# A change to a kernel

A Trainium2 kernel in raw Bass. Each change is traced through the code before it is run; then its result is given, and at the end why.

## The inputs

From the reference program:

~~~python
D_MODEL = 1024
BATCH = 1
SEQ = 512
DEPTH = 1
HEAD_DIM = 64
SWA_HEADS = 8
SWA_KV_HEADS = 2
SWA_WINDOW = 128
DSA_HEADS = 8
DSA_KV_RANK = 128
IDX_HEADS = 8
IDX_DIM = 64
IDX_TOPK_MAX = 256
DSA_QBLOCK = 128
REL_BUCKETS = 32
REL_MAX_DIST = 128
N_SELF_HEADS = SWA_HEADS + DSA_HEADS
MEM_LEN = 256
MEM_HEADS = 4
MEM_HEAD_DIM = D_MODEL // MEM_HEADS
D_FF = 4 * D_MODEL
DN_ALPHA = (2.0 * DEPTH) ** 0.25
DN_BETA = (8.0 * DEPTH) ** -0.25
LN_EPS = 1e-5
NEG_INF = -1e30
IN_SPLITS = (SWA_HEADS * HEAD_DIM,
             SWA_KV_HEADS * HEAD_DIM,
             SWA_KV_HEADS * HEAD_DIM,
             DSA_HEADS * HEAD_DIM,
             DSA_KV_RANK,
             IDX_HEADS * IDX_DIM,
             IDX_DIM,
             IDX_HEADS)
D_IN = sum(IN_SPLITS)
MIX_WIDTH = (SWA_HEADS + DSA_HEADS) * HEAD_DIM
DEPTH_2 = 2
NUM_MIXERS = 4
RMS_EPS = 1e-6
ROPE_THETA = 500000.0
ATTN_BLOCK = 128
SSM_D_INNER = 2 * D_MODEL
SSM_HEAD_DIM = 64
SSM_D_STATE = 128
SSM_N_GROUPS = 8
def setup_inputs(seed=0):
    out = dict(first_inputs(seed))
    for name, value in second_inputs(seed + 1).items():
        if name != "x":
            out[name + "_2"] = value
    return out
def setup_inputs(seed=0):
    import zlib
    import numpy as np
    out = dict(_drawn_inputs(seed))
    spreads = {}
    factors = {'ln_emb_b': 3.269,
     'b_in': 5.532,
     'swa_sinks': 8.0,
     'dsa_kv_norm_g': 7.299,
     'idx_k_ln_g': 5.038,
     'idx_k_ln_b': 8.0,
     'b_o': 4.535,
     'ln1_b': 3.667,
     'xa_bq': 8.0,
     'xa_bkv': 7.695,
     'xa_bo': 4.431,
     'ln2_b': 3.874,
     'b_up': 7.208,
     'b_down': 5.194,
     'ln3_b': 3.869,
     'final_norm_w_2': 2.852,
     'ssm_conv_b_2': 2.93,
     'ssm_D_2': 6.553,
     'ssm_norm_w_2': 3.889,
     'mla_q_norm_w_2': 8.0,
     'mla_kv_norm_w_2': 8.0}
    for name, (base, spread) in spreads.items():
        noise = np.random.default_rng([zlib.crc32(name.encode()), seed]).standard_normal(out[name].shape)
        drawn = base * np.exp(spread * noise) if base else spread * noise
        out[name] = __import__('jax').numpy.asarray(drawn.astype(out[name].dtype))
    for name, factor in factors.items():
        out[name] = (out[name] * factor).astype(out[name].dtype)
    return out
~~~

## The kernel

This version passes the check below. Parts that the changes do not touch are left out, as marked.

~~~python
import concourse.bass as bass
from concourse import mybir
from contextlib import ExitStack
from collections import deque
import numpy as np
F32 = mybir.dt.float32
F32R = mybir.dt.float32r
ACT = mybir.ActivationFunctionType
ALU = mybir.AluOpType
AX = mybir.AxisListType.X
T, D = 512, 1024
ALPHA = 2.0 ** 0.25
EPS1, EPS2 = 1e-5, 1e-6
NEG = -1e30
GONE = -3e38
UNIT = 2048
NRAW, NSPL = 3, 2
# ... lines 18 to 78 left out
    def mla_out(quarter):
        for m in range(2):
            full("mo", 4, 512, lambda I, r=512 * quarter, o=512 * m: _slab(I["mla_out_w_2"][0][r:r + 512], ar(o, o + 512)))
# ... lines 82 to 127 left out
def constants():
# ... lines 129 to 133 left out
    causal = np.where(i[None, :] <= i[:, None], 0, NEG).astype(f)
# ... lines 135 to 155 left out
    def wait_ge(self, sem, n):
        if self.passed.get(sem.name, 0) < n:
            self.passed[sem.name] = n
            self.engine.wait_ge(sem, n)
class Order:
    def __init__(self, pools):
        self.steps = []
        self.count = {}
        self.base = {}
        self.free = {name: deque((i, ()) for i in range(n)) for name, n in pools.items()}
        self.place = {}
    def add(self, step, signals, slots):
        assert (step, None) not in self.base, step
        self.base[step, None] = True
        for sem, n in signals.items():
            self.base[step, sem] = self.count.get(sem, 0)
            self.count[sem] = self.count.get(sem, 0) + n
            self.base[step, sem, "end"] = self.count[sem]
        for what, key, how in slots:
# ... lines 175 to 177 left out
            else:
                i, _, pool = self.place[key]
                after = tuple((sem, self.base[step, sem] + n if n else self.count[sem]) for sem, n in how)
                self.free[pool].append((i, after))
        self.steps.append(step)
    def value(self, sem, step, i=None):
        return self.base[step, sem] + i if i else self.base[step, sem, "end"]
def program(nc, xT, memT, wall, cols, rows, cst, hot, table, wuk, wuv, out, scr):
    ctx = ExitStack()
    with ctx:
        sems = {}
        def S(name):
            if name not in sems:
                sems[name] = ctx.enter_context(nc.semaphore(name))
            return sems[name]
        order = Order({"ps": 8, "tmp": 4, "LGS": 2, "LGB": 2, "QL": 2, "mx": 3, "XDT": 2, "XDE": 2, "BTK": 2,
                       "CBM": 2, "STT": 3, "GY": 1, "PM": 2, "PMT": 2, "mm": 4})
        def on(sem, *step, i=None):
# ... lines 196 to 202 stand in the diff
            for s in shape[1:]:
                n *= s
            off = top[0] if at is None else at
            if at is None:
                top[0] += (n + 31) // 32 * 32
            assert off + n <= 229344, (name, off + n)
            return nc.alloc_sbuf_tensor_at(name, shape, dt, offset=off)
# ... lines 210 to 216 left out
        BH = sb("BH", [128, 8, T], F32R)
        BL = sb("BL", [128, 8, T], F32R)
# ... lines 219 to 222 left out
        KT = sb("KT", [128, 5 * 128])
        ident, tri, stri, causal, flip = (KT[:, 128 * i:128 * i + 128] for i in range(5))
# ... lines 225 to 308 left out
        QCL = sb("QCL", [128, 5, T], F32R)
        KR = sb("KR", [128, T], at=stat_at + 2048)
        QC = sb("QC", [128, 5, T], at=top[0])
        QN = [sb(f"QN{i}", [128, 2, T]) for i in range(2)]
# ... lines 313 to 319 stand in the diff
        pools = {"ps": banks, "tmp": tmps, "LGS": LGS, "LGB": LGB, "QL": QLS, "mx": mxs, "XDT": XDT, "XDE": XDE,
                 "BTK": BTK, "CBM": CBM, "STT": STT, "GY": [GY], "PM": PM, "PMT": PMT, "mm": mms}
        def slot(*key):
            i, _, pool = order.place[key]
            return pools[pool][i]
        def taken(e, *key):
            for sem, n in order.place[key][1]:
                e.wait_ge(S(sem), n)
            return slot(*key)
        def f32(ap):
            return ap.bitcast(F32)
        colat = {}
        o = 0
        for name, n, _ in column_list():
# ... lines 334 to 339 left out
        for name, n, _ in row_list():
# ... lines 341 to 347 left out
        for _, w in units:
# ... lines 349 to 351 left out
        for i, (key, _) in enumerate(units):
# ... lines 353 to 357 left out
        DRAIN = {"wk": "a_km", "iq": "a_win", "cbik": "a_win", "qa": "a_win", "kv": "a_win", "qb": "a_win",
# ... lines 359 to 376 left out
        def pj_slots(u, m, j, part):
            key, K, tiles, mode, _ = info[u]
            signals, slots = {}, []
# ... lines 380 to 387 left out
            if key in ("cq", "uq"):
# ... lines 389 to 393 left out
                else:
                    sem = {"cq": "a_qc", "uq": "a_qn"}[key]
                    signals[sem] = 1
                    slots.append(("close", bank, [(sem, 0)]))
                return signals, slots
            sem = DRAIN[key]
# ... lines 400 to 415 left out
            slots.append(("close", bank, [(sem, at)]))
# ... lines 417 to 419 left out
        def squares(e, j, q):
            ks = (2 * q, 2 * q + 1)
            signals = {"a_sq": sum(k < 8 for k in ks), "p_sq": sum(k >= 2 for k in ks)}
# ... lines 423 to 435 left out
        LOWS = ((0, 1), (2, 3, 4), (5, 6, 7))
        def normed(e, j, q):
# ... lines 438 to 442 left out
            signals, slots = {"d_n": len(ks), "a_xh": len(ks), "d_xl": len(LOWS[q])}, []
# ... lines 444 to 453 left out
        def one(signal_n, key, pool, sem, at=0):
            return signal_n, [("open", key, pool), ("close", key, [(sem, at)])]
# ... lines 456 to 481 left out
        def scan0(g, c):
            slots = [("open", ("ga", g, c), "ps"), ("open", ("XDT", g, c), "XDT")]
            signals = {"p_ga": 1, "d_xd": 1, "p_cb": 1, "d_cb": 1, "d_es": 1}
# ... lines 485 to 493 left out
        def scan1(g, c):
            slots, signals = [], {"p_y": 1}
            if c == 0:
                slots += [("open", ("y", g, a), "ps") for a in range(2)]
            if c < 3:
                slots += [("open", ("st", g, c), "ps"), ("open", ("STT", g, c), "STT")]
                signals.update(p_st=1, d_st=2 if c else 1)
                slots += [("close", ("BTK", g, c), [("p_st", 0)]), ("close", ("XDE", g, c), [("p_st", 0)]),
                          ("close", ("st", g, c), [("d_st", 0)])]
                if c:
                    slots.append(("close", ("STT", g, c - 1), [("d_st", 0), ("p_y", 0)]))
            else:
                slots.append(("close", ("STT", g, 2), [("p_y", 0)]))
            slots.append(("close", ("XDT", g, c), [("p_y", 0)]))
            return signals, slots
        def latent(k0):
            k1 = {0: 3, 3: 5}[k0]
            slots = [("open", ("lv", k0), "ps")]
            for k in range(k0, k1):
                slots += [("open", ("ls", k), "tmp"), ("close", ("ls", k), [("p_lt", k - k0 + 1)])]
# ... lines 514 to 536 stand in the diff
            return signals, slots + [("close", k, s) for k, s in keys_sems]
        SPEC = {
            "mem": lambda i: ({"a_mh": 1, "d_ml": 1}, []),
            "split": lambda u: ({"a_hi": 1, low[u]: 1}, []),
# ... lines 541 to 617 left out
        def emit(kind, *a):
            order.add((kind, *a), *SPEC[kind](*a))
# ... lines 620 to 626 left out
        def project(key, tiles, K, meta=None):
            u = at[0]
            assert units[u][0] == key, (units[u], key)
            info[u] = (key, K, tiles, "all", meta)
            for m in range(tiles):
                emit("pj", u, m, None, 0)
                if K == 8:
                    yield
                    emit("pj", u, m, None, 1)
                yield
            unit_done()
# ... lines 638 to 666 left out
        def run(*gens):
            for g in gens:
                for _ in g:
                    pass
        def chain(*gens):
            for g in gens:
                yield from g
        def weave(main, side, ratio=1.0):
            due, on_ = 0.0, True
            for _ in main:
                due += ratio
                while due >= 1 and on_:
                    due -= 1
                    on_ = next(side, "end") != "end"
            run(side)
# ... lines 682 to 725 left out
        for _ in range(4):
# ... lines 727 to 749 left out
        main = chain(project("qa", 2, 8, 6), project("qa", 2, 8, 8), project("kv", 2, 8), project("qb", 2, 8, 12),
                     project("qb", 2, 8, 14))
# ... lines 752 to 760 left out
        for _ in range(6):
# ... lines 762 to 824 left out
        def zipped(gens):
            gens = list(gens)
            live = []
# ... lines 828 to 886 left out
        for g in range(1, 8):
            main = group_in(g)
# ... lines 889 to 904 left out
        weave(project("cq", 2, 8), emits("lt", 0), 0.9)
        def gate_in(p):
            yield from project("mz", 2, 8, p)
            emit("zs", p)
        def pair_in(p):
            yield from project("uq", 3, 3, p)
            u = at[0]
            info[u] = ("ukv", 2, 4, "all", p)
            emit("kn", p)
            yield
            for j in (0, 2):
# ... lines 916 to 952 stand in the diff
        def span(j):
            return ALL if j is None else HALF[j]
        def last_part(u, m, j):
            return ("pj", u, m, j, 1 if info[u][1] == 8 else 0)
        def unit_end(u):
            if units[u][0] == "wv":
                return "p_mv", ("mv", u - first["wv"], 1, 1)
            key, K, tiles, mode, meta = info[u]
            if key == "ukv":
                return "p_vv", ("vv", meta, 2)
            return "p_pj", last_part(u, tiles - 1, None if mode == "all" else 1)
        def residual(e, j, k):
            if e in (1, 2):
                return last_part(first["wo" if e == 1 else "xo"] + 2 + k // 4, k % 4, j)
# ... lines 967 to 986 left out
        def tensor_program(e):
            def mm(o_, l, r_, start, stop):
                return nc.tensor.matmul(o_, l, r_, start=start, stop=stop, skip_group_check=True)
            def tr(o_, i_):
                k = i_.shape[0]
                return nc.tensor.transpose(o_, i_, ident[0:k, 0:k])
# ... lines 993 to 996 left out
            def right(u, k, j):
                key, K, tiles, mode, meta = info[u]
# ... lines 999 to 1007 left out
                if key == "wo":
# ... lines 1009 to 1013 left out
                    kk = k + 4 * late
                    return BH[:, kk, :], BL[:, kk, :]
                if key == "xo":
                    kk = k + 4 * (u >= first["xo"] + 2)
                    e.wait_ge(*on("d_cvv", "cv", kk // 2, i=kk % 2 + 1))
                    return BH[:, kk, :], BL[:, kk, :]
                if key == "down":
                    c = meta[0] if meta else 3
                    e.wait_ge(*on("d_hid", *last_hidden(c, k)))
                    return hidden(c)[0][:, k, :], hidden(c)[1][:, k, :]
                if key == "so":
                    kk = k if meta == 0 else k if meta == 1 else 6 + k
                    g = kk // 2 + (0 if meta == 0 else 4)
                    e.wait_ge(*on("d_yl", "g4", g, i=kk % 2 + 1))
                    return BH[:, kk, :], BL[:, kk, :]
# ... lines 1029 to 1035 stand in the diff
                return QCH[:, k, :], QCL[:, k, :]
            def last_hidden(c, k):
                u = up_unit(c, k // 2)
                return last_part(u, k % 2, 1 if info[u][3] == "in" else None)
            def pj(u, m, j, part):
                key, K, tiles, mode, meta = info[u]
# ... lines 1042 to 1046 left out
                c = slice(128 * m, 128 * m + 128)
# ... lines 1048 to 1103 left out
            def ix(n, h):
                N = 128 * (n + 1)
                pr = slice(64 * (h % 2), 64 * (h % 2) + 64)
# ... lines 1107 to 1115 left out
            def sl(n, g):
                w = 256 if n else 128
                ks = 128 * (n - 1) if n else 0
                for b in range(2):
                    o_ = taken(e, "sl", n, g, b)
                    e.wait_ge(*on("a_win", *last_part(first["kv"], 1, None)))
                    pr = slice(64 * b, 64 * b + 64)
# ... lines 1123 to 1126 left out
            def dq(n, g):
                for b in range(2):
# ... lines 1129 to 1131 left out
                    pr = slice(64 * b, 64 * b + 64)
# ... lines 1133 to 1288 left out
            def kn(p):
# ... lines 1290 to 1292 left out
                for m in range(2):
                    o_ = taken(e, "kn", p, m)
                    c = slice(128 * m, 128 * m + 128)
# ... lines 1296 to 1299 left out
            def vv(p, j):
                h, l = weights(unit_of("ukv", p), 2)
                bank = taken(e, "vv", p, j)
                for a in range(2):
                    c = slice(128 * (j + a), 128 * (j + a) + 128)
                    o_ = bank[:, 256 * a:256 * a + 256]
                    for k in range(2):
                        mm(o_, QCH[:, 3 + k, c], h[:, k, 256:512], k == 0, False)
# ... lines 1308 to 1342 stand in the diff
        def scalar_program(e):
            def act(o_, i_, func, bias=0.0, scale=1.0, accum=None):
                if accum is None:
                    return nc.scalar.activation(o_, i_, func, bias=bias, scale=scale)
                return nc.scalar.activation(o_, i_, func, bias=bias, scale=scale, accum_out=accum)
            def exp_table():
                nc.scalar.preload_act_table_set("natural_log_exp_and_others")
            def rsqrt(o_, i_, eps, sem, step, scale=1.0):
                e.wait_ge(*on("g_on", "init"))
                act(o_, i_, ACT.Ln, epst[0:o_.shape[0], 0 if eps == EPS1 else 1:][:, 0:1], scale).then_inc(S(sem), 1)
                e.wait_ge(*on(sem, *step, i=order_of(sem, step)))
                return act(o_, o_, ACT.Exp, scale=-0.5)
            def order_of(sem, step):
                return {"a_rs": 1, "a_lr": 1, "a_gr": 1}[sem]
            def init():
                exp_table()
            def mem(i):
                ks = slice(4 * i, 4 * i + 4)
                e.wait_ge(S(f"s_m{i}"), 16)
                act(MH[:, ks, :], MEM[:, ks, :], ACT.Copy).then_inc(S("a_mh"), 1)
            def split(u):
                n = units[u][1]
                e.wait_ge(S(f"s_raw{u % NRAW}"), 16 * (u // NRAW + 1))
                if u >= NSPL:
                    sem, step = unit_end(u - NSPL)
# ... lines 1368 to 1373 left out
            def sq(ep, j, q):
                hs = span(j)
                for k in (2 * q, 2 * q + 1):
                    if k >= 8:
                        continue
                    buf = taken(e, "sq", ep, j, k)
# ... lines 1380 to 1411 left out
            def pj(u, m, j, part):
                key, K, tiles, mode, meta = info[u]
# ... lines 1414 to 1429 left out
                elif key == "kv":
                    for g in range(2):
                        pr, other = slice(64 * g, 64 * g + 64), slice(64 - 64 * g, 128 - 64 * g)
# ... lines 1433 to 1437 left out
                elif key == "up":
                    c, u_ = meta
                    k = 2 * u_ + m
                    buf = taken(e, "up", u, m)
# ... lines 1442 to 1454 left out
                elif key == "z":
                    group_free(meta)
                    act(ZS[meta % 2][:, m, :], ps, ACT.Copy).then_inc(S("a_z"), 1)
                elif key == "dt":
# ... lines 1459 to 1463 left out
                    act(e_, u_, ACT.Exp, scale=-1.0).then_inc(S("a_dt"), 1)
                    e.wait_ge(*on("d_dt", *step, i=1))
                    act(l_, u_, ACT.Ln).then_inc(S("a_dt"), 1)
                    act(negA[:, :], col("ssm_A_log_2")[0:32, :], ACT.Exp).then_inc(S("a_dt"), 1)
                elif key == "cq":
                    k = 2 * (u - first["cq"]) + m
                    latent_free()
                    act(QC[:, k, :], ps, ACT.Copy).then_inc(S("a_qc"), 1)
                elif key == "uq":
# ... lines 1473 to 1483 stand in the diff
                    e.wait_ge(*on("p_y", "g1", g - 2, 3))
                    e.wait_ge(*on("g_ec", "g0", g - 2, 3))
            def latent_free():
                e.wait_ge(*on("d_yl", "g4", 7))
# ... lines 1488 to 1494 stand in the diff
                bc, bi, buf = slot("bc"), slot("bi"), taken(e, "bt")
                for j in range(4):
                    e.wait_ge(*on("d_bt", "bt0", i=6))
                    act(buf[:, 64 * j:64 * j + 64], IKn[:, j, 0:64], ACT.Square, accum=st[:, 16 + j:17 + j]).then_inc(S("a_bt"), 1)
# ... lines 1499 to 1502 left out
                act(st[:, 20:24], st[:, 20:24], ACT.Exp, scale=-0.5).then_inc(S("a_bt"), 1)
                for j in range(4):
                    c = slice(128 * j, 128 * j + 128)
                    act(buf[:, c], bc[:, c], ACT.Square, accum=st[:, j:j + 1]).then_inc(S("a_bt"), 1)
# ... lines 1507 to 1509 left out
                act(st[:, 4:8], st[:, 4:8], ACT.Exp, scale=-0.5).then_inc(S("a_bt"), 1)
            def bt1():
                e.wait_ge(*on("p_bt", "bt1", i=1))
                e.wait_ge(*on("d_bt", "bt0"))
                act(IKT[:, :], slot("bi1")[:, :], ACT.Copy).then_inc(S("a_kt"), 1)
                e.wait_ge(*on("p_bt", "bt1"))
                act(CT[:, :], slot("bc1")[:, :], ACT.Copy).then_inc(S("a_kt"), 1)
            def ix(n, h):
                N = 128 * (n + 1)
                buf = taken(e, "ixt", n, h)
# ... lines 1520 to 1524 left out
            def softmax(L, small, w, n, g):
                step = ("sl" if w == "s" else "dl", n, g)
                nm_, sm, es = (small[:, 4 * i:4 * i + 4] for i in (1, 2, 3))
# ... lines 1528 to 1588 left out
            def ce(h):
                m, nm_, sm = (mxx[:, 12 * (h % 2) + 4 * i:12 * (h % 2) + 4 * i + 4] for i in range(3))
# ... lines 1591 to 1640 left out
            def g2(g):
                for a in range(2):
                    buf = taken(e, "gs", g, a)
                    e.wait_ge(*on("d_gy", "g2", g, i=2 * a + 2))
                    act(buf[:, :], slot("GY", g)[:, a, :], ACT.Square).then_inc(S("a_gs"), 1)
            def g3(g):
                buf = taken(e, "gr", g)
                e.wait_ge(*on("p_gv", "g3", g))
                rsqrt(buf[:, :], slot("gv", g)[:, :], EPS2, "a_gr", ("g3", g)).then_inc(S("a_gr"), 1)
            def g4(g):
                for a in range(2):
# ... lines 1652 to 1655 left out
                    act(BH[:, k, :], slot("GY", g)[:, a, :], ACT.Copy).then_inc(S("a_yh"), 1)
            def lt(k0):
                k1 = {0: 3, 3: 5}[k0]
                for k in range(k0, k1):
                    buf = taken(e, "ls", k)
                    u = first["cq"] + k // 2
                    e.wait_ge(*on("a_qc", *last_part(u, k % 2, 1 if info[u][3] == "in" else None)))
                    act(buf[:, :], QC[:, k, :], ACT.Square).then_inc(S("a_ls"), 1)
                buf = taken(e, "lr", k0)
                e.wait_ge(*on("p_lt", "lt", k0))
                rsqrt(buf[:, :], slot("lv", k0)[:, :], EPS2, "a_lr", ("lt", k0), 1.0 / (128 * (k1 - k0))).then_inc(S("a_lr"), 1)
                for k in range(k0, k1):
                    e.wait_ge(*on("d_ln2", "lt", k0, i=k - k0 + 1))
                    act(QCH[:, k, :], QC[:, k, :], ACT.Copy).then_inc(S("a_qh"), 1)
            def kn(p):
                pair_free(p)
                for m in range(2):
                    e.wait_ge(*on("p_kn", "kn", p, i=m + 1))
                    act(KN[p % 2][:, m, :], slot("kn", p, m)[:, :], ACT.Copy).then_inc(S("a_kn"), 1)
            def vv(p, j):
                e.wait_ge(*on("p_vv", "vv", p, j))
                act(VV[p % 2][:, j:j + 2, :], slot("vv", p, j)[:, :].rearrange("p (a s) -> p a s", a=2), ACT.Copy
# ... lines 1678 to 1704 stand in the diff
                else:
                    e.wait_ge(*on("p_pj", *last_part(place["mo"][2 * (p // 2 - 1) + 1], 3, None)))
            play(dict(init=init, mem=mem, split=split, rb1=rb1, sq=sq, rs=rs, nm=nm, al=al, pj=pj, bt0=bt0, bt1=bt1, ix=ix, va=va,
                      sl=sl, dl=dl, dv=dv, tu=tu, sv=sv, dq=dq, do=do, mvl=mvl, mv=mv, uv=uv, ce=ce, ct=ct, cv=cv, dc1=dc1, sx=sx,
                      gate=gate, g0=g0, g2=g2, g3=g3, g4=g4, lt=lt, kn=kn, vv=vv, zs=zs, qk=qk, pt=pt, pv=pv))
        def vector_program(e):
            tt = nc.vector.tensor_tensor
            cp = nc.vector.tensor_copy
            def ts(o_, a, s1, s2, f1, f2=None):
                if f2 is None:
                    return nc.vector.tensor_scalar(o_, a, s1, None, f1)
                return nc.vector.tensor_scalar(o_, a, s1, s2, f1, f2)
            def stt(o_, a, s, b, f1, f2):
                return nc.vector.scalar_tensor_tensor(out=o_, in0=a, scalar=s, in1=b, op0=f1, op1=f2)
            def peak(o_, a):
                return nc.vector.tensor_reduce(o_, a, AX, ALU.max)
# ... lines 1721 to 1761 left out
            def nm(ep, j, q):
# ... lines 1763 to 1775 left out
                for k in range(3 * q, 3 * q + 3):
                    if k < 8:
                        e.wait_ge(*on("a_rs", "rs", ep, j))
                        gk = col(g, k + 8 * (ep == "r1"))
                        if ep in ("r0", "r1"):
                            buf = taken(e, "nt", ep, j, k)
# ... lines 1782 to 1789 left out
            def pj(u, m, j, part):
                key, K, tiles, mode, meta = info[u]
# ... lines 1792 to 1812 left out
                elif key == "up":
                    c, u_ = meta
                    k = 2 * u_ + m
                    buf = slot("up", u, m)
# ... lines 1817 to 1830 left out
                elif key == "dt":
# ... lines 1832 to 1835 left out
                    ts(u_, e_, 1.0, None, ALU.add).then_inc(S("d_dt"), 1)
                    e.wait_ge(*on("a_dt", *step, i=4))
                    ts(u_, u_, 1.0, None, ALU.subtract).then_inc(S("d_dt"), 1)
                    own(2)
                    ts(s_, u_, 0.0, None, ALU.is_equal).then_inc(S("d_dt"), 1)
                    own(3)
                    tt(u_, u_, s_, ALU.add).then_inc(S("d_dt"), 1)
                    own(4)
                    nc.vector.reciprocal(q_, u_).then_inc(S("d_dt"), 1)
                    own(5)
                    tt(l_, l_, q_, ALU.mult).then_inc(S("d_dt"), 1)
                    own(6)
                    tt(l_, l_, s_, ALU.add).then_inc(S("d_dt"), 1)
                    own(7)
                    tt(l_, l_, e_, ALU.mult).then_inc(S("d_dt"), 1)
                    own(8)
                    stt(e_, x, 0.0, l_, ALU.max, ALU.add).then_inc(S("d_dt"), 1)
                    e.wait_ge(*on("a_dt", *step, i=5))
                    ts(negA[:, :], negA[:, :], -1.0, None, ALU.mult).then_inc(S("d_dt"), 1)
                    own(10)
# ... lines 1856 to 1862 stand in the diff
                    rope(QR[meta % 2], slot("pj", u, m, j), step, u)
                elif key == "cq" and 2 * (u - first["cq"]) + m == 5:
                    rope(KR, slot("pj", u, m, j), step, u)
            def rope(dst, ps, step, u):
                e.wait_ge(*on("p_pj", *step))
                e.wait_ge(S("s_cs"), 16)
                tt(dst[:, :], ps[:, :], CS[:, 0, :], ALU.mult).then_inc(S("d_rope"), 1)
                buf = taken(e, "rope", u)
                for q in range(4):
                    s_, d_ = 32 * (q ^ 1), 32 * q
                    tt(buf[d_:d_ + 32, :], ps[s_:s_ + 32, :], CS[s_:s_ + 32, 1, :], ALU.mult).then_inc(S("d_rope"), 1)
                e.wait_ge(*on("d_rope", *step, i=5))
                tt(dst[:, :], dst[:, :], buf[:, :], ALU.add).then_inc(S("d_rope"), 1)
            def bt0():
# ... lines 1877 to 1881 left out
                nc.vector.tensor_reduce(st[:, 8:12], i3[:, :, 0:64], AX, ALU.add).then_inc(S("d_bt"), 1)
                own(1)
                ts(st[:, 12:16], st[:, 8:12], -1.0 / 64, None, ALU.mult).then_inc(S("d_bt"), 1)
# ... lines 1885 to 1904 left out
            def ix(n, h):
                N = 128 * (n + 1)
                s = SC[n - 1][:, :]
                buf = slot("ixt", n, h)
# ... lines 1909 to 1958 left out
            def dl(n, g):
                N = 128 * (n + 1)
# ... lines 1961 to 2022 left out
            def cs(h):
                m, nm_, sm = (mxx[:, 12 * (h % 2) + 4 * i:12 * (h % 2) + 4 * i + 4] for i in range(3))
# ... lines 2025 to 2031 left out
            def ce(h):
                sm = mxx[:, 12 * (h % 2) + 8:12 * (h % 2) + 12]
# ... lines 2034 to 2099 left out
            def g2(g):
                gy = taken(e, "GY", g)
                for a in range(2):
# ... lines 2103 to 2106 left out
                    tt(gy[:, a, :], gy[:, a, :], ZS[g % 2][:, a, :], ALU.mult).then_inc(S("d_gy"), 1)
            def g4(g):
                gy, rg = slot("GY", g), slot("gr", g)
                e.wait_ge(*on("a_gr", "g3", g))
                for a in range(2):
                    stt(gy[:, a, :], gy[:, a, :], col("ssm_norm_w_2", 2 * g + a), rg[:, :], ALU.mult, ALU.mult).then_inc(S("d_gn"), 1)
                for a in range(2):
                    k = (2 * g + a) % 8
                    e.wait_ge(*on("a_yh", "g4", g, i=a + 1))
                    tt(BL[:, k, :], gy[:, a, :], f32(BH[:, k, :]), ALU.subtract).then_inc(S("d_yl"), 1)
            def lt(k0):
                k1 = {0: 3, 3: 5}[k0]
                name = "mla_q_norm_w_2" if k0 == 0 else "mla_kv_norm_w_2"
                buf = slot("lr", k0)
                e.wait_ge(*on("a_lr", "lt", k0))
                for k in range(k0, k1):
                    stt(QC[:, k, :], QC[:, k, :], col(name, k - k0), buf[:, :], ALU.mult, ALU.mult).then_inc(S("d_ln2"), 1)
# ... lines 2124 to 2161 stand in the diff
        def pool_program(e):
            tt = nc.gpsimd.tensor_tensor
            def init():
                for tile, v in ((on1k[:, :], 1.0 / 1024), (on256[:, :], 1.0 / 256), (on1[:, :], 1.0), (epst[:, 0:1], EPS1),
                                (epst[:, 1:2], EPS2)):
                    nc.gpsimd.memset(tile, v).then_inc(S("g_on"), 1)
            def split(u):
# ... lines 2169 to 2172 left out
                tt(wlo[u % NSPL][:, 0:n], raw[u % NRAW][:, 0:n], f32(whi[u % NSPL][:, 0:n]), ALU.subtract).then_inc(S("g_lo"), 1)
            def pj(u, m, j, part):
                key, K, tiles, mode, meta = info[u]
# ... lines 2176 to 2180 left out
                tt(ssum[:, :], R[:, 0, :] if k == 1 else ssum[:, :], R[:, k, :], ALU.add).then_inc(S("g_sum"), 1)
            def dl(n, g):
# ... lines 2183 to 2185 left out
                for a in range(4):
                    buf = taken(e, "db", n, g, a)
# ... lines 2188 to 2269 left out
        def _(e):
            sync_program(Lane(e))
        @block.tensor
        def _(e):
            tensor_program(Lane(e))
        @block.scalar
        def _(e):
            scalar_program(Lane(e))
        @block.vector
        def _(e):
            vector_program(Lane(e))
        @block.gpsimd
        def _(e):
            pool_program(Lane(e))
def kernel(**inputs):
    import concourse.bacc as _bacc
    from concourse.bass_utils import run_bass_kernel_spmd as _run
    I = {k: np.asarray(v) for k, v in inputs.items()}
    cst, hot = constants()
    rel = I["rel_bias"]
    arrays = {
        "xT": np.ascontiguousarray(I["x"][0].T),
        "memT": np.ascontiguousarray(I["mem"][0].T),
        "wall": np.concatenate([f(I) for _, _, f in weight_units()], axis=1),
        "cols": np.concatenate([f(I) for _, _, f in column_list()], axis=1),
        "rows": np.ascontiguousarray(np.broadcast_to(np.concatenate([f(I) for _, _, f in row_list()])[None], (128, NROW))),
        "cst": cst,
        "hot": hot,
        "table": np.concatenate([rel, np.ones((1, 16), rel.dtype)]),
# ... lines 2299 to 2305 stand in the diff
    program(nc, *args, out, scr)
    r = _run(nc, [arrays], core_ids=[0])
    return np.ascontiguousarray(r.results[0]["outT"].T)[None]
~~~

## The check

Each version is built for the chip and then run in the instruction-level simulator with its race detector on. The run must end, and the outputs must be finite and agree with the reference within bounds. A version can fail by a data race, a semaphore race, a deadlock, NaN or inf, wrong values, a read of memory that it has not written, or a refusal by the build. The simulator fills memory that was never written with NaN and refuses most reads of bytes that still belong to an earlier tile. The race detector takes semaphore waits and drains, with what follows from them, as order. Queue order serves between TensorE's matmuls and transposes, except in the row-tile case below; on another engine it does not order a compute instruction's write after an earlier compute instruction's read, whatever the distance. It also counts as data races, when nothing orders them, two engines on one PSUM bank and 32-partition quadrant, reads included; two matmuls from different row tiles of one tiling mode into one bank and quadrant; and two Pool instructions in which different Q7 cores both read or both write the same 16 partitions, the cores being counted from each operand's start partition. A wait on an engine's compute instruction covers its earlier compute instructions. Most reads of SBUF or PSUM bytes last written under another tensor's name are refused, padding included.

## Change 1, to the kernel above

~~~diff
--- before.py
+++ after.py
@@ -196,7 +196,7 @@
             return S(sem), order.value(sem, step, i)
         def before(sem, *step):
             return S(sem), order.base[step, sem]
-        base = 16512
+        base = 256
         top = [base]
         def sb(name, shape, dt=F32, at=None):
             n = 4
@@ -313,7 +313,7 @@
         QR = [sb(f"QR{i}", [128, T]) for i in range(2)]
         KN = [sb(f"KN{i}", [128, 2, T], at=b_at + 8192 + 4096 * i) for i in range(2)]
         VV = [sb(f"VV{i}", [128, 4, 256], at=b_at + 24576 + 4096 * i) for i in range(2)]
-        ZM = sb("ZM", [128, 2, T])
+        ZM = [sb(f"ZM{i}", [128, 2, T]) for i in range(2)]
         PM = [sb(f"PM{i}", [128, T]) for i in range(2)]
         PMT = [sb(f"PMT{i}", [128, 4, 128]) for i in range(2)]
         mms = [sb(f"mm{i}", [128, 4]) for i in range(4)]
@@ -514,23 +514,32 @@
             slots += [("open", ("lr", k0), "tmp"), ("close", ("lv", k0), [("a_lr", 1)]),
                       ("close", ("lr", k0), [("d_ln2", 0)])]
             return {"a_ls": k1 - k0, "p_lt": k1 - k0, "a_lr": 2, "d_ln2": k1 - k0, "a_qh": k1 - k0, "d_ql": k1 - k0}, slots
-        def mla_logits(p, a, n):
-            return {"p_qk": 1, "d_qk": 3, "a_pe": 1, "d_dv2": 2}, [
-                ("open", ("qk", p, a, n), "ps"), ("open", ("mm", p, a, n), "mm"), ("open", ("PM", p, a, n), "PM"),
-                ("close", ("qk", p, a, n), [("a_pe", 0)]), ("close", ("mm", p, a, n), [("d_dv2", 0)])]
-        def mla_turn(p, a, n):
-            sem = "a_pt" if n % 2 else "d_pt"
-            return {"p_pt": 1, sem: 1}, [
-                ("open", ("pt", p, a, n), "ps"), ("close", ("PM", p, a, n), [("p_pt", 0)]),
-                ("open", ("PMT", p, a, n), "PMT"), ("close", ("pt", p, a, n), [(sem, 0)])]
-        def mla_values(p, a, n):
-            slots = [("open", ("o", p, a), "ps")] if n == 0 else []
-            signals = {"p_pv": 1}
-            slots.append(("close", ("PMT", p, a, n), [("p_pv", 0)]))
+        def mla_logits(p, n):
+            slots = []
+            for a in range(2):
+                slots += [("open", ("qk", p, a, n), "ps"), ("open", ("mm", p, a, n), "mm"), ("open", ("PM", p, a, n), "PM")]
+            for a in range(2):
+                slots += [("close", ("qk", p, a, n), [("a_pe", a + 1)]), ("close", ("mm", p, a, n), [("d_dv2", 2 * a + 2)])]
+            return {"p_qk": 2, "d_qk": 6, "a_pe": 2, "d_dv2": 4}, slots
+        def mla_turn(p, n):
+            slots = []
+            for a in range(2):
+                slots += [("open", ("pt", p, a, n), "ps"), ("close", ("PM", p, a, n), [("p_pt", a + 1)]),
+                          ("open", ("PMT", p, a, n), "PMT")]
+            for a in range(2):
+                slots.append(("close", ("pt", p, a, n), [("a_pt" if a else "d_pt", 0)]))
+            return {"p_pt": 2, "a_pt": 1, "d_pt": 1}, slots
+        def mla_values(p, n):
+            signals, slots = {"p_pv": 2}, []
+            for a in range(2):
+                if n == 0:
+                    slots.append(("open", ("o", p, a), "ps"))
+                slots.append(("close", ("PMT", p, a, n), [("p_pv", a + 1)]))
+                if n == 3:
+                    slots += [("open", ("og", p, a), "tmp"), ("close", ("o", p, a), [("d_og", a + 1)]),
+                              ("close", ("og", p, a), [("d_ol", a + 1)])]
             if n == 3:
-                signals.update(d_og=1, a_oh=1, d_ol=1)
-                slots += [("open", ("og", p, a), "tmp"), ("close", ("o", p, a), [("d_og", 0)]),
-                          ("close", ("og", p, a), [("d_ol", 0)])]
+                signals.update(d_og=2, a_oh=2, d_ol=2)
             return signals, slots
         def many(names, keys_sems, **signals):
             slots = [("open", k, "ps") for k, _ in keys_sems]
@@ -916,37 +925,44 @@
                 emit("vv", p, j)
                 yield
             unit_done()
-        def attend(p, a, n):
-            emit("qk", p, a, n)
+        def attend(p, n):
+            emit("qk", p, n)
             yield
             yield
-            emit("pt", p, a, n)
+            emit("pt", p, n)
             yield
-            emit("pv", p, a, n)
-        def staged(items):
-            items = list(items)
+            emit("pv", p, n)
+        def attends():
+            items = [attend(p, n) for p in range(8) for n in range(4)]
             live = deque()
             while items or live:
-                if items:
-                    live.append(items.pop(0))
-                for g in list(live):
-                    if next(g, "end") == "end":
-                        live.remove(g)
-                yield
-        def attends(p):
-            return staged(attend(p, a, n) for a in range(2) for n in range(4))
+                for half in range(2):
+                    if items and half == 0:
+                        live.append(items.pop(0))
+                    for g in list(live):
+                        if next(g, "end") == "end":
+                            live.remove(g)
+                    yield
+        def paced(main, steps, side, n):
+            done = 0
+            for i, _ in enumerate(main):
+                while done < n * (i + 1) // steps:
+                    next(side, None)
+                    done += 1
         def mla_out(i):
             for _ in range(2):
                 yield from project("mo", 4, 4, i)
         weave(gate_in(0), emits("lt", 3), 0.9)
         run(pair_in(0))
+        heads_of = attends()
         for p in range(1, 8):
             before_ = [gate_in(p - 1)] if p > 1 else []
             if p in (3, 5, 7):
-                weave(chain(*before_, mla_out((p - 3) // 2), pair_in(p)), attends(p - 1), 0.6)
+                paced(chain(*before_, mla_out((p - 3) // 2), pair_in(p)), 18, heads_of, 8)
             else:
-                weave(chain(*before_, pair_in(p)), attends(p - 1), 1.1 if p > 1 else 1.9)
-        weave(chain(gate_in(7), project("mo", 8, 2, 3)), attends(7), 1.0)
+                paced(chain(*before_, pair_in(p)), 10 if p > 1 else 6, heads_of, 8)
+        paced(chain(gate_in(7), project("mo", 8, 2, 3)), 12, heads_of, 10)
+        run(heads_of)
         between(half_out("mo", 1, 8, 2), [rms_norm("r2", j) for j in range(2)] + [1.6])
         assert at[0] == len(units)
         ALL = slice(0, T)
@@ -1029,7 +1045,7 @@
                 if key == "mo":
                     q = 3 if meta is None else meta
                     kk = k + 2 * (meta is None)
-                    e.wait_ge(*on("d_ol", "pv", 2 * q + kk // 2, kk % 2, 3))
+                    e.wait_ge(*on("d_ol", "pv", 2 * q + kk // 2, 3, i=kk % 2 + 1))
                     return BH[:, kk, :], BL[:, kk, :]
                 assert key == "uq"
                 e.wait_ge(*on("d_ql", "lt", 0, i=k + 1))
@@ -1308,35 +1324,41 @@
                         mm(o_, QCH[:, 3 + k, c], l[:, k, 256:512], False, False)
                         t = mm(o_, QCL[:, 3 + k, c], h[:, k, 256:512], False, k == 1)
                 t.then_inc(S("p_vv"), 1)
-            def qk(p, a, n):
+            def qk(p, n):
                 i = p % 2
-                pr = slice(64 * a, 64 * a + 64)
                 N = 128 * (n + 1)
                 c = slice(128 * n, 128 * n + 128)
-                o_ = taken(e, "qk", p, a, n)
                 u = unit_of("uq", p)
-                e.wait_ge(*on("a_qn", *last_part(u, 1, None)))
-                e.wait_ge(*on("a_kn", "kn", p))
-                mm(o_[:, 0:N], QN[i][:, a, c], KN[i][:, a, 0:N], True, False)
+                outs = []
+                for a in range(2):
+                    outs.append(taken(e, "qk", p, a, n))
+                    e.wait_ge(*on("a_qn", *last_part(u, a, None)))
+                    e.wait_ge(*on("a_kn", "kn", p, i=a + 1))
+                    mm(outs[a][:, 0:N], QN[i][:, a, c], KN[i][:, a, 0:N], True, False)
                 e.wait_ge(*on("d_rope", *last_part(u, 2, None)))
-                mm(o_[:, 0:N], QR[i][pr, c], KR[pr, 0:N], False, True).then_inc(S("p_qk"), 1)
-            def pt(p, a, n):
-                o_ = taken(e, "pt", p, a, n)
-                pm = slot("PM", p, a, n)
-                e.wait_ge(*on("d_dv2", "qk", p, a, n))
-                for j in range(n + 1):
-                    t = tr(o_[:, 128 * j:128 * j + 128], pm[:, 128 * j:128 * j + 128])
-                t.then_inc(S("p_pt"), 1)
-            def pv(p, a, n):
+                for a in range(2):
+                    pr = slice(64 * a, 64 * a + 64)
+                    mm(outs[a][:, 0:N], QR[i][pr, c], KR[pr, 0:N], False, True).then_inc(S("p_qk"), 1)
+            def pt(p, n):
+                e.wait_ge(*on("d_dv2", "qk", p, n, i=2))
+                for a in range(2):
+                    o_ = taken(e, "pt", p, a, n)
+                    pm = slot("PM", p, a, n)
+                    e.wait_ge(*on("d_dv2", "qk", p, n, i=2 * a + 2))
+                    for j in range(n + 1):
+                        t = tr(o_[:, 128 * j:128 * j + 128], pm[:, 128 * j:128 * j + 128])
+                    t.then_inc(S("p_pt"), 1)
+            def pv(p, n):
                 i = p % 2
                 c = slice(128 * n, 128 * n + 128)
-                o_ = taken(e, "o", p, a) if n == 0 else slot("o", p, a)
-                pmt = slot("PMT", p, a, n)
-                e.wait_ge(*on("a_pt" if n % 2 else "d_pt", "pt", p, a, n))
-                e.wait_ge(*on("a_vv", "vv", p, 2))
-                for j in range(n + 1):
-                    t = mm(o_[:, c], VV[i][:, j, 128 * a:128 * a + 128], pmt[:, j, :], j == 0, j == n)
-                t.then_inc(S("p_pv"), 1)
+                for a in range(2):
+                    o_ = taken(e, "o", p, a) if n == 0 else slot("o", p, a)
+                    pmt = slot("PMT", p, a, n)
+                    e.wait_ge(*on("a_pt" if a else "d_pt", "pt", p, n))
+                    e.wait_ge(*on("a_vv", "vv", p, 2))
+                    for j in range(n + 1):
+                        t = mm(o_[:, c], VV[i][:, j, 128 * a:128 * a + 128], pmt[:, j, :], j == 0, j == n)
+                    t.then_inc(S("p_pv"), 1)
             play(dict(pj=pj, rb0=rb0, rb1=rb1, mean=mean, sq=sq, bt0=bt0, bt1=bt1, ix=ix, va=va, sl=sl, dq=dq, dl=dl, tu=tu,
                       sv=sv, do=do, mv=mv, uv=uv, cs=cs, ct=ct, cv=cv, dc0=dc0, dc1=dc1, sx=sx, g0=g0, g1=g1, g3=g3, lt=lt,
                       kn=kn, vv=vv, qk=qk, pt=pt, pv=pv))
@@ -1473,11 +1495,11 @@
                     pair_free(meta)
                     act(QN[meta % 2][:, m, :], ps, ACT.Copy).then_inc(S("a_qn"), 1)
                 elif key == "mz":
-                    if meta:
-                        e.wait_ge(*on("d_og", "pv", meta - 1, 1, 3))
+                    if meta > 1:
+                        e.wait_ge(*on("d_og", "pv", meta - 2, 3))
                     else:
                         latent_free()
-                    act(ZM[:, m, :], ps, ACT.Copy).then_inc(S("a_mz"), 1)
+                    act(ZM[meta % 2][:, m, :], ps, ACT.Copy).then_inc(S("a_mz"), 1)
             def group_free(g):
                 if g > 1:
                     e.wait_ge(*on("d_gy", "g2", g - 2))
@@ -1488,7 +1510,7 @@
                 e.wait_ge(*on("p_gv", "g3", 7))
             def pair_free(p):
                 if p > 1:
-                    e.wait_ge(*on("p_pv", "pv", p - 2, 1, 3))
+                    e.wait_ge(*on("p_pv", "pv", p - 2, 3))
                 else:
                     e.wait_ge(*on("d_ql", "lt", 3))
             def bt0():
@@ -1678,27 +1700,28 @@
                     ).then_inc(S("a_vv"), 1)
             def zs(p):
                 e.wait_ge(*on("a_mz", *last_part(unit_of("mz", p), 1, None)))
-                act(ZM[:, :, :], ZM[:, :, :], ACT.Silu).then_inc(S("a_zs"), 1)
+                act(ZM[p % 2][:, :, :], ZM[p % 2][:, :, :], ACT.Silu).then_inc(S("a_zs"), 1)
                 exp_table()
-            def qk(p, a, n):
+            def qk(p, n):
                 N = 128 * (n + 1)
-                sm, pm = slot("mm", p, a, n), taken(e, "PM", p, a, n)
-                e.wait_ge(*on("d_qk", "qk", p, a, n))
-                act(pm[:, 0:N], slot("qk", p, a, n)[:, 0:N], ACT.Exp, sm[:, 1:2], 192.0 ** -0.5, sm[:, 2:3]).then_inc(S("a_pe"), 1)
-            def pt(p, a, n):
-                if n % 2 == 0:
-                    return
-                pmt = taken(e, "PMT", p, a, n)
-                e.wait_ge(*on("p_pt", "pt", p, a, n))
-                act(pmt[:, 0:n + 1, :], slot("pt", p, a, n)[:, 0:128 * n + 128].rearrange("p (j q) -> p j q", q=128), ACT.Copy
+                for a in range(2):
+                    sm, pm = slot("mm", p, a, n), taken(e, "PM", p, a, n)
+                    e.wait_ge(*on("d_qk", "qk", p, n, i=3 * a + 3))
+                    act(pm[:, 0:N], slot("qk", p, a, n)[:, 0:N], ACT.Exp, sm[:, 1:2], 192.0 ** -0.5, sm[:, 2:3]
+                        ).then_inc(S("a_pe"), 1)
+            def pt(p, n):
+                pmt = taken(e, "PMT", p, 1, n)
+                e.wait_ge(*on("p_pt", "pt", p, n))
+                act(pmt[:, 0:n + 1, :], slot("pt", p, 1, n)[:, 0:128 * n + 128].rearrange("p (j q) -> p j q", q=128), ACT.Copy
                     ).then_inc(S("a_pt"), 1)
-            def pv(p, a, n):
+            def pv(p, n):
                 if n < 3:
                     return
-                k = (2 * p + a) % 4
-                e.wait_ge(*on("d_og", "pv", p, a, n))
                 mixed_free(p)
-                act(BH[:, k, :], slot("og", p, a)[:, :], ACT.Copy).then_inc(S("a_oh"), 1)
+                for a in range(2):
+                    k = (2 * p + a) % 4
+                    e.wait_ge(*on("d_og", "pv", p, n, i=a + 1))
+                    act(BH[:, k, :], slot("og", p, a)[:, :], ACT.Copy).then_inc(S("a_oh"), 1)
             def mixed_free(p):
                 if p < 2:
                     e.wait_ge(*on("p_pj", *last_part(place["so"][-1], 7, 1)))
@@ -1856,7 +1879,7 @@
                     ts(x, e_, negA[:, 0:1], None, ALU.mult).then_inc(S("d_dt"), 1)
                 elif key == "uq" and m == 2:
                     if meta > 1:
-                        e.wait_ge(*on("p_pv", "pv", meta - 2, 1, 3))
+                        e.wait_ge(*on("p_pv", "pv", meta - 2, 3))
                     else:
                         e.wait_ge(*on("d_ql", "lt", 3))
                         e.wait_ge(*on("p_lt", "lt", 3))
@@ -2124,38 +2147,42 @@
                 for k in range(k0, k1):
                     e.wait_ge(*on("a_qh", "lt", k0, i=k - k0 + 1))
                     tt(QCL[:, k, :], QC[:, k, :], f32(QCH[:, k, :]), ALU.subtract).then_inc(S("d_ql"), 1)
-            def qk(p, a, n):
+            def qk(p, n):
                 N = 128 * (n + 1)
                 c = slice(128 * n, 128 * n + 128)
-                o_, sm, pm = slot("qk", p, a, n), taken(e, "mm", p, a, n), slot("PM", p, a, n)
-                step = ("qk", p, a, n)
-                e.wait_ge(*on("p_qk", *step))
-                tt(o_[:, c], o_[:, c], causal, ALU.add).then_inc(S("d_qk"), 1)
-                e.wait_ge(*on("d_qk", *step, i=1))
-                peak(sm[:, 0:1], o_[:, 0:N]).then_inc(S("d_qk"), 1)
-                e.wait_ge(*on("d_qk", *step, i=2))
-                ts(sm[:, 1:2], sm[:, 0:1], -(192.0 ** -0.5), None, ALU.mult).then_inc(S("d_qk"), 1)
-                e.wait_ge(*on("a_pe", *step))
-                nc.vector.reciprocal(sm[:, 3:4], sm[:, 2:3]).then_inc(S("d_dv2"), 1)
-                e.wait_ge(*on("d_dv2", *step, i=1))
-                ts(pm[:, 0:N], pm[:, 0:N], sm[:, 3:4], None, ALU.mult).then_inc(S("d_dv2"), 1)
-            def pt(p, a, n):
-                if n % 2:
-                    return
-                pmt = taken(e, "PMT", p, a, n)
-                e.wait_ge(*on("p_pt", "pt", p, a, n))
-                cp(pmt[:, 0:n + 1, :], slot("pt", p, a, n)[:, 0:128 * n + 128].rearrange("p (j q) -> p j q", q=128)
+                step = ("qk", p, n)
+                for a in range(2):
+                    o_, sm = slot("qk", p, a, n), taken(e, "mm", p, a, n)
+                    e.wait_ge(*on("p_qk", *step, i=a + 1))
+                    tt(o_[:, c], o_[:, c], causal, ALU.add).then_inc(S("d_qk"), 1)
+                    e.wait_ge(*on("d_qk", *step, i=3 * a + 1))
+                    peak(sm[:, 0:1], o_[:, 0:N]).then_inc(S("d_qk"), 1)
+                    e.wait_ge(*on("d_qk", *step, i=3 * a + 2))
+                    ts(sm[:, 1:2], sm[:, 0:1], -(192.0 ** -0.5), None, ALU.mult).then_inc(S("d_qk"), 1)
+                for a in range(2):
+                    sm, pm = slot("mm", p, a, n), slot("PM", p, a, n)
+                    e.wait_ge(*on("a_pe", *step, i=a + 1))
+                    nc.vector.reciprocal(sm[:, 3:4], sm[:, 2:3]).then_inc(S("d_dv2"), 1)
+                    e.wait_ge(*on("d_dv2", *step, i=2 * a + 1))
+                    ts(pm[:, 0:N], pm[:, 0:N], sm[:, 3:4], None, ALU.mult).then_inc(S("d_dv2"), 1)
+            def pt(p, n):
+                pmt = taken(e, "PMT", p, 0, n)
+                e.wait_ge(*on("p_pt", "pt", p, n, i=1))
+                cp(pmt[:, 0:n + 1, :], slot("pt", p, 0, n)[:, 0:128 * n + 128].rearrange("p (j q) -> p j q", q=128)
                    ).then_inc(S("d_pt"), 1)
-            def pv(p, a, n):
+            def pv(p, n):
                 if n < 3:
                     return
-                k = (2 * p + a) % 4
-                buf = taken(e, "og", p, a)
-                e.wait_ge(*on("p_pv", "pv", p, a, n))
                 e.wait_ge(*on("a_zs", "zs", p))
-                tt(buf[:, :], slot("o", p, a)[:, :], ZM[:, a, :], ALU.mult).then_inc(S("d_og"), 1)
-                e.wait_ge(*on("a_oh", "pv", p, a, n))
-                tt(BL[:, k, :], buf[:, :], f32(BH[:, k, :]), ALU.subtract).then_inc(S("d_ol"), 1)
+                for a in range(2):
+                    k = (2 * p + a) % 4
+                    buf = taken(e, "og", p, a)
+                    e.wait_ge(*on("p_pv", "pv", p, n, i=a + 1))
+                    tt(buf[:, :], slot("o", p, a)[:, :], ZM[p % 2][:, a, :], ALU.mult).then_inc(S("d_og"), 1)
+                for a in range(2):
+                    k = (2 * p + a) % 4
+                    e.wait_ge(*on("a_oh", "pv", p, n, i=a + 1))
+                    tt(BL[:, k, :], slot("og", p, a)[:, :], f32(BH[:, k, :]), ALU.subtract).then_inc(S("d_ol"), 1)
             play(dict(mem=mem, split=split, xsum=xsum, rb0=rb0, sq=sq, nm=nm, pj=pj, bt0=bt0, ix=ix, tk=tk, sl=sl, dl=dl, dv=dv,
                       tu=tu, sv=sv, do=do, mvl=mvl, uv=uv, cs=cs, ce=ce, ct=ct, cv=cv, dc0=dc0, dc1=dc1, sx=sx, g0=g0, g1=g1,
                       g2=g2, g4=g4, lt=lt, qk=qk, pt=pt, pv=pv))
@@ -2299,7 +2326,7 @@
         "wuk": np.ascontiguousarray(I["dsa_w_uk"][0].transpose(0, 2, 1).reshape(4, 128, 128).transpose(1, 0, 2)),
         "wuv": np.ascontiguousarray(I["dsa_w_uv"][0].transpose(1, 0, 2)),
     }
-    nc = _bacc.Bacc("TRN2", target_bir_lowering=False, num_devices=1)
+    nc = _bacc.Bacc("TRN2", target_bir_lowering=False, num_devices=1, dynamic_dma_scratch_size=128)
     args = [nc.dram_tensor(k, a.shape, mybir.dt.from_np(a.dtype), kind="ExternalInput").ap() for k, a in arrays.items()]
     out = nc.dram_tensor("outT", (D, T), F32, kind="ExternalOutput").ap()
     scr = nc.dram_tensor("scr", (8, 2, 384), F32, kind="Internal").ap()
~~~

### Trace

1. Hunks in order.
- `base` goes from 16512 to 256.
- `ZM` becomes a pair of [128, 2, T] tiles.
- `mla_logits`, `mla_turn` and `mla_values` handle both heads per step: p_qk 2, d_qk 6, a_pe 2, d_dv2 4, p_pt 2, a_pt 1, d_pt 1, p_pv 2. Pools are ps, mm, PM, PMT and tmp.
- `attend`, `attends` and the new `paced` change how attention steps interleave with projections.
- `right` for `mo` waits on `("pv", 2q + kk//2, 3)` with `i=kk % 2 + 1`.
- PE `qk`, `pt` and `pv` loop over `a`.
- Scalar `mz`, `pair_free`, `zs`, `qk`, `pt` and `pv` change, as do vector `uq` rope, `qk`, `pt` and `pv`.
- `dynamic_dma_scratch_size=128` is added.

2. Space. The base falls by 16256 bytes and `ZM` adds 4096 bytes per partition, so the top of SBUF drops by at least 12160. The `assert off + n <= 229344` is met with more room than before. A scratch of 128 bytes ends below the base of 256. Tiles given with `at=` follow variables such as `b_at` and `stat_at`, whose definitions are left out.

3. Are the pools deep enough within one step? `mla_logits` opens 2 qk banks, 2 mm and 2 PM. Pools mm (4) and PM (2) suffice if `pt` closes PM before the next `qk`. In `attends`, item k makes its first `next` at half-step 2k (`qk`), its second at 2k+1 (nothing), its third at 2k+2 (`pt`) and its fourth at 2k+3 (`pv`). At half-step 2k+2 the older generator stands first in `live`, so `pt` of k precedes `qk` of k+1 and PM is returned. PMT is opened at 2k+2 and closed at 2k+3, before the next `pt` at 2k+4. Two `o` banks are held from n = 0 to n = 3. The pools hold.

4. Semaphore indices in `qk`. Vector makes d_qk 1, 2, 3 for a = 0 and 4, 5, 6 for a = 1, and waits `3*a + 1` and `3*a + 2` before dependent reads. Scalar waits `3*a + 3`. Scalar makes a_pe 1 and 2, and vector waits `a + 1`. d_dv2 runs 1, 2, 3, 4; PE waits 2, then `2 * a + 2`. The counts match the declared signals. The qk bank closes on a_pe `a + 1`, after vector's peak, which the scalar wait on d_qk already covers.

5. PSUM conflicts. Can the two heads collide? PE writes `outs[0]` and `outs[1]` in distinct banks, because both are opened before either closes. The K = 64 matmuls at rows 0 to 63 and 64 to 127 go to different banks. While vector adds `causal` in bank a = 1, scalar reads bank a = 0. For `pt`, vector reads bank 0 after p_pt 1 while PE writes bank 1. Nothing is shared.

6. Double-buffered `ZM`. `mz` of p overwrites `ZM[p % 2]` after d_og of `("pv", p-2, 3)`, whose end value is 2, both heads. For p below 2 it waits `latent_free`. Vector reads `ZM[p % 2]` after a_zs. The buffer is ordered, provided the waited step stands earlier in the order.

7. The waits on earlier attention steps now rest on `paced` placing them early enough, where the removed `weave` ended with `run(side)` for each p. Item k is (p, n) with k = 4p + n, so `pv(p, 3)` falls at half-step 8p + 9.
- p = 1: `pair_in(1)` yields 3 (uq) + 1 (kn) + 2 (vv) = 6, steps is 6, so half-steps 0 to 7 are done.
- p = 2: 4 (mz, K = 8, two yields per tile) + 6 = 10, so half-steps 8 to 15 are done. `pv(0, 3)` is half-step 9. The first `uq` of p = 2 comes after i = 3, where `8*4//10` = 3 half-steps (8, 9, 10) are done. `pair_free(2)` is satisfied.

8. p = 3: main is `chain(gate_in(2), mla_out(0), pair_in(3))`, yielding 4 + 8 + 6 = 18, and steps is 18. After each i, `done` reaches `8*(i+1)//18`: i = 0 gives 0, i = 1 gives 0, i = 2 gives 1, i = 3 gives 32//18 = 1, i = 4 gives 40//18 = 2. Period 3 starts at half-step 16. After i = 3 only half-step 16 has run, giving `pt(1, 3)` and `qk(2, 0)`. Main then resumes: it emits `zs(2)`, enters `project("mo", 4, 4, 0)`, and runs `emit("pj", u, 0, None, 0)` before yielding i = 4. Only after that yield does half-step 17 run, which emits `pv(1, 3)`.

9. Does that `pj` need `pv(1, 3)`? In `right`, meta is 0, so q = 0 and kk = k, for k from 0 to 3 since K = 4. For k = 2 the line `e.wait_ge(*on("d_ol", "pv", 2 * q + kk // 2, 3, i=kk % 2 + 1))` names `("pv", 1, 3)`, i = 1. That increment comes from vector's `pv(1, 3)`, whose product first waits `on("p_pv", "pv", p, n, i=a + 1)`. p_pv is raised by PE's `pv(1, 3)`, which stands after the waiting `pj` in the PE program. The cycle is PE `pj` mo -> vector d_ol -> PE `pv(1, 3)` -> behind PE `pj` mo.

10. Could another line break it? `on` reads `order.value`, computed from the full order, so no assertion fires; the threshold is simply reached later. `play` is left out; every slot and base rests on its following `order.steps`. The previous version ran `attends(p - 1)` to its end inside each p, so `pv(1, 3)` stood before `mla_out(0)` there. The only remaining doubt is whether the left-out PE `pj` calls `right` for all k; a K = 4 contraction needs all four.

11. Remaining places. p = 5 and p = 7 show the same offset: `pv(p-2, 3)` is the second half-step of the period, with one done before the first `mo`. In the last `paced`, `10*4//12` = 3 half-steps precede `mo`, so `pv(6, 3)` at 57 (the period starts at 56) is in time. `mixed_free(2)` waits for a `mo` unit of period 3, while `pv(2, 3)` is half-step 25 in period 4, which is fine.

12. Weighing: semaphore counts, banks and buffers close. The order at p = 3 makes PE wait for a value that depends on a later PE instruction, on every schedule. The forecast is a run that stops with PE in the first `mo` projection.

Verdict before the run: it deadlocks (chance of passing: 4 in 100).

### Result

The version deadlocked.

~~~text
DeadlockException: Deadlock detected!
simulate(): machine quiescent with 54 timeline(s) still parked — deadlock:
  core 0 I-12228: parked on SemWait { wait: SyncWait { sync_type: semaphore, id: 219, ant_name: Some("d_og"), wait_mode: sem_ge_imm, wait_value: Some(3), wait_reg: None }, receive_overhead_ns: 8 }
  core 0 I-15557: parked on SemWait { wait: SyncWait { sync_type: semaphore, id: 124, ant_name: Some("p_pj"), wait_mode: sem_ge_imm, wait_value: Some(267), wait_reg: None }, receive_overhead_ns: 11 }
  core 0 I-16774: parked on SemWait { wait: SyncWait { sync_type: semaphore, id: 109, ant_name: Some("a_hi"), wait_mode: sem_ge_imm, wait_value: Some(109), wait_reg: None }, receive_overhead_ns: 35 }
[cut]
~~~

## Trying a fix

Step 9 found it. `d_og` >= 3 is the first increment of `("pv", 1, 3)`, after two from `("pv", 0, 3)`; its wait is scalar's in `pv`. The `a_hi` 109 wait is likely a follower. Two half-steps must precede `mo`; rounding up supplies them at p = 3, 5, 7.

~~~diff
--- before.py
+++ after.py
@@ -947,5 +947,5 @@
             done = 0
             for i, _ in enumerate(main):
-                while done < n * (i + 1) // steps:
+                while done < -(-n * (i + 1) // steps):
                     next(side, None)
                     done += 1
~~~

After i = 3, 32/18 rounds up to 2, so `pv(p - 2, 3)` precedes the first `mo` step at p = 3, 5 and 7. Period totals stay 8 and 10. Each early attention step needs only a pair or gate finished in an earlier period, and bank use stays within 8. The remaining risk is a race or layout fault, from the moved base or the 4096 bytes that `ZM` adds, hidden so far by the deadlock. Chance of passing: 80 in 100.

The patched version passed the check.

The run confirms that `pv` of (1, 3) had to precede the first `mo` projection; the patched version was not run on a chip. It cures the order and weakens no wait, but moves other half-steps earlier too; the spacing stays as even as with the floor. Passing 16 for 18 would also reach 2 at i = 3, but would run 9 half-steps in that period. "Each early attention step needs only a pair or gate finished in an earlier period" is false: `pv` of (7, 3) needs `zs(7)` of its own period, and `mixed_free` waits for `mo` units. "Bank use stays within 8" and the likely follower rest on left-out lines.

## Why change 1 failed

The rule comes from the code: a wait whose increment depends on a later instruction of the same stream cannot be met. Before the change, `weave` ended with `run(side)`, which put all of `attends(p - 1)` ahead of the next p. A chip would hang too (not run); the debugging page of the Trainium skill lists unsatisfiable semaphore waits as a cause of hangs.

The trace in hindsight. The forecast was right. Steps 8 and 9 decided it, and both hold: one half-step has run in that period after i = 3, and `pv` of (1, 3) is half-step 8 + 9 = 17. Step 10's doubt about the left-out PE `pj` is settled by the deadlock and by a repair that changes only the pacing. Steps 2, 3 and 10 leaned on left-out lines: the `at=` offsets, the total of banks held from `ps`, and `play`. The patched version keeps the offsets and `play` unchanged and passed, which supports them; for the banks the pass speaks for the new pacing. Step 11's p = 5 and p = 7 have the same fault, and the same rounding up removes it; the stopped run showed only p = 3.

To carry over. When a change replaces a side generator run to its end by a paced one carried across periods, count for each period which side steps precede the first main step that waits on them, and check that no engine waits on its own later instruction, directly or through another engine.
